# A change to a kernel

A Trainium2 kernel in Tile. Each change is traced through the code before it is run; then its result is given, and at the end why.

## The inputs

From the reference program:

~~~python
D_MODEL = 1024
BATCH = 1
SEQ = 512
DEPTH = 2
DEC_BATCH = 8
DEC_SEQ = 1
PAST_LEN = 4096
PAGE_SIZE = 128
N_MIXERS = 2
N_POOL_LAYERS = (DEPTH + 1) // 2
N_DN_LAYERS = DEPTH // 2
POOL_WINDOWS = (2, 4, 8, 16)
N_POOL_GROUPS = len(POOL_WINDOWS)
POOL_GD = D_MODEL // N_POOL_GROUPS
POOL_BUF = max(POOL_WINDOWS) - 1
DN_HEAD_DIM = 128
DN_HEADS = D_MODEL // DN_HEAD_DIM
DN_DIM = DN_HEADS * DN_HEAD_DIM
DN_CONV = 4
DN_CHUNK = 64
DT_MIN = 0.001
DT_MAX = 0.1
D_FF = ((8 * D_MODEL // 3 + 127) // 128) * 128
FFN_CONV = 3
NORM_EPS = 1e-6
kernel_name = "hybrid_pool_gdn_convffn_step"
_drawn_inputs = setup_inputs
def setup_inputs(seed: int = 0) -> dict:
    key = jax.random.key(seed)
    ks = jax.random.split(key, 22)
    f32 = jnp.float32
    def nrm(k, shape, s):
        return jax.random.normal(k, shape, f32) * s
    dn_in_cols = 4 * DN_DIM + 2 * DN_HEADS
    dt = jnp.exp(jax.random.uniform(ks[10], (N_DN_LAYERS, DN_HEADS), f32)
                 * (math.log(DT_MAX) - math.log(DT_MIN)) + math.log(DT_MIN))
    return {
        'x_prompt': nrm(ks[0], (BATCH, SEQ, D_MODEL), 1.0),
        'x_sample': nrm(ks[1], (DEC_BATCH, DEC_SEQ, D_MODEL), 1.0),
        'state_pool_buf': nrm(ks[2], (N_POOL_LAYERS, DEC_BATCH, POOL_BUF, D_MODEL), 1.0),
        'state_dn_conv': nrm(ks[3], (N_DN_LAYERS, DEC_BATCH, DN_CONV - 1, 3 * DN_DIM), 1.0),
        'state_dn_ssm': nrm(ks[4], (N_DN_LAYERS, DEC_BATCH, DN_HEADS, DN_HEAD_DIM, DN_HEAD_DIM), DN_HEAD_DIM ** -0.5),
        'state_ffn_conv': nrm(ks[5], (DEPTH, DEC_BATCH, FFN_CONV - 1, 2 * D_FF), 1.0),
        'norm1_w': 1.0 + nrm(ks[6], (DEPTH, D_MODEL), 0.02),
        'norm2_w': 1.0 + nrm(ks[7], (DEPTH, D_MODEL), 0.02),
        'final_norm_w': 1.0 + nrm(ks[8], (D_MODEL,), 0.02),
        'pool_w': nrm(ks[9], (N_POOL_LAYERS, N_POOL_GROUPS, POOL_GD, POOL_GD), POOL_GD ** -0.5),
        'pool_scale': 1.0 + nrm(ks[11], (N_POOL_LAYERS, D_MODEL), 0.1),
        'dn_w_in': nrm(ks[12], (N_DN_LAYERS, D_MODEL, dn_in_cols), D_MODEL ** -0.5),
        'dn_conv_w': nrm(ks[13], (N_DN_LAYERS, DN_CONV, 3 * DN_DIM), DN_CONV ** -0.5),
        'dn_a_log': jnp.log(jax.random.uniform(ks[14], (N_DN_LAYERS, DN_HEADS), f32, 1.0, 16.0)),
        'dn_dt_bias': dt + jnp.log(-jnp.expm1(-dt)),
        'dn_o_norm_w': 1.0 + nrm(ks[15], (N_DN_LAYERS, DN_HEAD_DIM), 0.02),
        'dn_w_out': nrm(ks[16], (N_DN_LAYERS, DN_DIM, D_MODEL), DN_DIM ** -0.5),
        'ffn_w_up': nrm(ks[17], (DEPTH, D_MODEL, 2 * D_FF), D_MODEL ** -0.5),
        'ffn_conv_w': nrm(ks[18], (DEPTH, FFN_CONV, 2 * D_FF), FFN_CONV ** -0.5),
        'ffn_conv_b': nrm(ks[19], (DEPTH, 2 * D_FF), 0.01),
        'ffn_w_down': nrm(ks[20], (DEPTH, D_FF, D_MODEL), D_FF ** -0.5),
    }
def setup_inputs(seed=0):
    import zlib
    import numpy as np
    out = dict(_drawn_inputs(seed))
    spreads = {}
    factors = {'final_norm_w': 2.919, 'dn_o_norm_w': 7.219, 'ffn_conv_b': 6.524}
    for name, (base, spread) in spreads.items():
        noise = np.random.default_rng([zlib.crc32(name.encode()), seed]).standard_normal(out[name].shape)
        drawn = base * np.exp(spread * noise) if base else spread * noise
        out[name] = __import__('jax').numpy.asarray(drawn.astype(out[name].dtype))
    for name, factor in factors.items():
        out[name] = (out[name] * factor).astype(out[name].dtype)
    return out
~~~

## The kernel

This version passes the check below. Parts that the changes do not touch are left out, as marked.

~~~python
from contextlib import ExitStack
import concourse.bass as bass
from concourse import mybir
from concourse.masks import make_identity
F32 = mybir.dt.float32
F32R = mybir.dt.float32r
AF = mybir.ActivationFunctionType
ALU = mybir.AluOpType
AX = mybir.AxisListType
PSUM = bass.MemoryType.PSUM
DRAM = bass.MemoryType.DRAM
T, B = 512, 8
NT = T + B
HS = (slice(0, 256), slice(256, NT))
HP = (slice(256, 512), slice(512, 776))
FP = slice(256, 776)
D, KD = 1024, 8
FF, KF = 2816, 22
NE = 2 * KF
NH, NCH = 8, 4
KQ = 6
NTC, TAIL = 5, 60
EPS = 1e-6
AHEAD = 2
PX = 4
PN = 0.3
PO = 0.75
PE_, PH, PL, PS = 1, 0.6, 0.5, 0.8
DOWN = ((0, 8), (8, 15), (15, 22))
GATES = (0, 1, 1, 6)
# ... lines 31 to 36 stand in the diff
for _p in range(NH // 2):
    _z = 24 + sum(GATES[:_p])
    DN_ORDER += [8 + 2 * _p, 2 * _p, 9 + 2 * _p, 1 + 2 * _p, 16 + 2 * _p, 17 + 2 * _p] + list(range(_z, _z + GATES[_p]))
V_N1, V_N2, V_NF, V_PS = 0, 16, 32, 40
V_DC, V_FC, V_FB, V_ON, NV = 48, 144, 408, 496, 497
class Clock:
    def __init__(self):
        self.at = {}
# ... lines 45 to 50 stand in the diff
        base = ap.offset
        if len(dims) and dims[0][0]:
            base %= dims[0][0]
        end = base + 1 + sum(abs(s) * (n - 1) for s, n in dims[1:])
        if ap.space == PSUM:
            return base // 512 * 512, (end + 511) // 512 * 512
        return base, end
    def ready(self, ap, write=False, pe=False):
        m = self.mem.get(ap.tensor.name)
        if m is None:
            return 0.0
        lo, hi = self._hull(ap)
        t = m[0]
        for a, b, w, r in m[1]:
            if a < hi and lo < b:
                t = max(t, 0.0 if pe else w, r if write else 0.0)
        return t
    def _touch(self, ap, t, write):
        m = self.mem.setdefault(ap.tensor.name, [0.0, []])
        lo, hi = self._hull(ap)
        for e in m[1]:
            if e[0] == lo and e[1] == hi:
                e[2 if write else 3] = max(t, e[2 if write else 3])
                return
        m[1].append([lo, hi, t if write else 0.0, 0.0 if write else t])
# ... lines 76 to 82 stand in the diff
            t = max(t, self.ready(x) + lag)
# ... lines 84 to 89 stand in the diff
        for x in outs:
            self._touch(x, end + extra, True)
def _n(ap):
    n = 1
    for s in ap.shape[1:]:
        n *= s
    return n
class Engine:
    def __init__(self, clock, raw, name):
        self.c, self.raw, self.name = clock, raw, name
    def __getattr__(self, op):
        f = getattr(self.raw, op)
        def call(*a, **k):
            r = f(*a, **k)
            self._note(op, a, k)
            return r
        return call
    def _note(self, op, a, k):
        is_ap = lambda x: hasattr(x, "tensor") and hasattr(x, "ap")
        args = list(a) + [v for key, v in k.items() if key not in ("out", "accum_out")]
        outs = [k[x] for x in ("out", "accum_out") if x in k]
# ... lines 111 to 117 stand in the diff
            self.c.dma[0] = t + 0.48
            self.c.dma[1] = max(t + 1.1, self.c.dma[1]) + 4 * outs[0].shape[0] * n / 3.6e5
            self.c.at[name] = t
            cost = 0.06
            extra = self.c.dma[1] + 0.9 - t
        elif name == "PE":
# ... lines 124 to 141 stand in the diff
                cost += 1.28
        elif name == "POOL":
            if k.get("op") == ALU.pow:
                cost = 0.3 + 0.164 * n
            elif op == "tensor_copy":
# ... lines 147 to 166 stand in the diff
    def tile(self, shape, dtype, name, tag=None, bufs=1):
        t = self.raw.tile(shape, dtype, tag=tag or name, name=name, bufs=bufs)
        s = self.tags.setdefault(tag or name, [])
        n = t[:].tensor.name
        if len(s) < bufs:
            s.append(n)
        else:
            self.c.mem[n] = [self.c.last(s.pop(0)), []]
            s.append(n)
        return t
    def free_at(self, tag, bufs):
        s = self.tags.get(tag, [])
        return 0.0 if len(s) < bufs else self.c.last(s[0])
class Background:
    def __init__(self, clock):
        self.c, self.tasks, self.seq = clock, [], 0
        self.ahead = 0.5
    def add(self, gen, prio=0):
        self.seq += 1
        self.tasks.append([prio, self.seq, gen, ((), None, None)])
        self.tasks.sort(key=lambda x: x[:2])
    def _when(self, need):
        aps, eng, cond = need
        if cond is not None and not cond():
            return None
        t = 0.0
        for x in aps:
            t = max(t, (x() if callable(x) else self.c.ready(x) + (0.27 if eng is None else 0.1)))
        if callable(eng):
            t = max(t, eng())
        elif eng is not None:
            t = max(t, self.c.at.get(eng, 0.0) - self.ahead)
        return t
    def step(self):
        now = self.c.at.get("PE", 0.0)
        for e in self.tasks:
            t = self._when(e[3])
            if t is not None and t <= now:
                try:
                    e[3] = next(e[2])
                except StopIteration:
                    self.tasks.remove(e)
                return True
        return False
    def run(self):
        while self.step():
            pass
    def until(self, cond):
        while not cond():
            if not self.step():
                ts = [t for t in (self._when(e[3]) for e in self.tasks) if t is not None]
                assert ts, "nothing can go on"
                self.c.at["PE"] = max(self.c.at["PE"], min(ts))
    def drain(self):
        self.until(lambda: not self.tasks)
    def settle(self, t):
        while self.c.at["PE"] < t:
            if not self.step():
                self.c.at["PE"] = min([t] + [x for x in (self._when(e[3]) for e in self.tasks) if x is not None])
class Weights:
    def __init__(self, E, raw, hi, lo, chunks):
        self.E, self.raw_p, self.hi_p, self.lo_p = E, raw, hi, lo
        self.chunks = chunks
        self.raw, self.hi, self.lo = {}, {}, {}
        self.nd = self.nh = self.nl = self.nt = 0
    def load(self):
        if self.nd < len(self.chunks) and self.nd < self.nl + 2:
            src, n = self.chunks[self.nd]
            t = self.raw_p.tile([128, 1024], F32, "wr", bufs=2)
            self.E["SP"].dma_start(out=t[:, :n], in_=src)
            self.raw[self.nd] = t
            self.nd += 1
    def adv_hi(self):
        i = self.nh
        if i < len(self.chunks) and i < self.nt + 3 and i < self.nd:
            n = self.chunks[i][1]
            t = self.hi_p.tile([128, 1024], F32R, "wh", bufs=3)
            self.E["ACT"].copy(t[:, :n], self.raw[i][:, :n])
            self.hi[i] = t
            self.nh += 1
    def adv_lo(self, eng="DVE"):
        i = self.nl
        if i < self.nh:
            n = self.chunks[i][1]
            raw, hi = self.raw.pop(i)[:, :n], self.hi[i][:, :n]
            if n == 256:
                raw, hi = (x.rearrange("p (k x) -> p k x", k=KD)[:, :, 16:32] for x in (raw, hi))
                lo = hi
# ... lines 255 to 257 left out
            self.E[eng].tensor_tensor(out=lo, in0=raw, in1=hi.bitcast(F32), op=ALU.subtract)
# ... lines 259 to 263 left out
    def peek(self, ahead=0):
# ... lines 265 to 269 left out
        return self.hi[i], self.lo.get(i)
    def done(self):
        self.hi.pop(self.nt)
        self.lo.pop(self.nt, None)
        self.nt += 1
def body(tc, a, o):
    nc = tc.nc
    c = Clock()
    E = {"DVE": Engine(c, nc.vector, "DVE"), "ACT": Engine(c, nc.scalar, "ACT"), "POOL": Engine(c, nc.gpsimd, "POOL"),
         "PE": Engine(c, nc.tensor, "PE"), "SP": Engine(c, nc.sync, "SP")}
# ... lines 280 to 287 left out
def _emit(tc, nc, clk, E, P, a, o):
    V, S, G, PE, SP = (E[k] for k in ("DVE", "ACT", "POOL", "PE", "SP"))
    cst, tr, psa, dram = (P[k] for k in ("cst", "tr", "psa", "dram"))
    class scope:
        def __init__(self, name, **k):
            self.cm = tc.tile_pool(name=name, bufs=1, reuse_waits="tile", **k)
        def __enter__(self):
            return Pool(clk, self.cm.__enter__())
# ... lines 296 to 301 left out
    def aux(name="aux"):
        k = min((k for k in banks if banks[k] is None), key=bank_at)
        banks[k] = (psd["p"] if k == "r3" else psa).tile([128, 512], F32, name, tag=k, bufs=1)[:]
        return banks[k]
    def give(p):
        k, = (k for k in banks if banks[k] is p)
        banks[k] = None
    aux_ok = lambda: None in banks.values()
    aux_free = lambda: min(bank_at(k) for k in banks if banks[k] is None)
    bc = lambda v, shape, axis: v.unsqueeze(axis).broadcast_to(shape)
# ... lines 312 to 329 left out
    for l in range(2):
        for e in range(NE):
            chunks.append((a["up"][l, e], 1024))
        for m in range(KD):
            for k0, k1 in DOWN:
                chunks.append((a["down"][l, m, :, k0 * 128:k1 * 128], (k1 - k0) * 128))
        if l == 0:
            chunks.append((a["dn_ab"], 256))
            for n in DN_ORDER:
                chunks.append((a["dn_in"][n], 1024))
            for m in range(KD):
                chunks.append((a["dn_out"][m], 1024))
    W = Weights(E, P["wr"], P["wh"], P["wl"], chunks)
    bg = Background(clk)
    def mm3(out, wh, wl, xh, xl, first, last):
        PE.matmul(out, wl, xh, start=first, stop=False)
        bg.run()
        PE.matmul(out, wh, xl, start=False, stop=False)
        bg.run()
        PE.matmul(out, wh, xh, start=False, stop=last)
        bg.run()
# ... lines 351 to 354 left out
    def act_table(name):
        if clk.table != TABLES[name]:
            nc.scalar.preload_act_table_set(name)
            clk.table = TABLES[name]
            clk.at["ACT"] = clk.at.get("ACT", 0.0) + 1.28
# ... lines 360 to 375 left out
    class Resid:
        def __init__(self, x, wcol, r8, spill=None):
# ... lines 378 to 380 left out
            if wcol is not None:
# ... lines 382 to 386 left out
        def flush(self):
            if self.pend is not None:
# ... lines 389 to 391 left out
        def post(self, m, s, ps, scale=None, defer=False):
            x = self.x[:, m, s]
            if scale is None:
# ... lines 395 to 397 left out
            if self.wcol is not None:
# ... lines 399 to 404 left out
            if self.spill is not None:
# ... lines 406 to 409 left out
            else:
                if s.start == 0 or self.sq is None:
# ... lines 412 to 416 left out
        def scaled(self, m, s):
            if self.wcol is None:
                S.activation(out=self.x[:, m, s], in_=self.x[:, m, s], func=AF.Copy, scale=col(V_NF + m))
        def fold(self, j):
            self.folded.append(j)
            s = FULL if j is None else HS[j]
# ... lines 423 to 429 left out
    def up_tile(res, klast=None, halves=None, mid=None):
        wh, wl = W.peek()
        if halves is None:
# ... lines 433 to 435 left out
        if klast is not None:
            order = [x for x in order if x[1] not in klast] + [x for x in order if x[1] in klast]
        seen = [0, 0]
        for j, k in order:
# ... lines 440 to 442 left out
            bg.run()
            if mid is not None and j == 0 and seen[0] == KD:
                mid()
        W.done()
        return ps if mid is None else None
# ... lines 448 to 468 left out
    def pool_mixer(pm, x, res, buf):
        xt = pm.tile([128, NTC, D], F32, "xt")
        rows = [128] * (NTC - 1) + [TAIL]
        outs = [slice(0, 128)] + [slice(128 + 113 * i, min(241 + 113 * i, T)) for i in range(NTC - 1)]
# ... lines 473 to 502 left out
        for i, t in enumerate(band):
# ... lines 504 to 508 left out
            for base, cm, step in ((0, -1, 1), (w - 1, 1, -1)):
                G.affine_select(out=t, in_=t, pattern=[[step, 128]], compare_op=ALU.is_ge, fill=0.0, base=base, channel_multiplier=cm)
# ... lines 511 to 546 left out
        for k in range(4, 8):
            pst.append(psa.tile([128, 512], F32, "ps_w", tag=("aux1", "aux0", "scan1", "scan0")[k - 4])[:])
        def diffs(c, ks=range(KD)):
            p, n = slice(0, rows[c]), outs[c].stop - outs[c].start
            for k in ks:
                b = band[k // 2][p, 0:128] if c == 0 else band[k // 2][p, 15:15 + n]
                PE.matmul(pst[k][:, outs[c]], xt[p, c, k * 128:k * 128 + 128], b, start=True, stop=True)
# ... lines 554 to 565 left out
        def take(k, eng):
            w = col(V_N1 + k)
            if eng is S:
# ... lines 569 to 602 left out
        W.adv_lo("POOL")
# ... lines 604 to 611 left out
        W.adv_lo("POOL")
# ... lines 613 to 644 left out
    def ffn(l, res, buf, mk, half0):
        rstd = res.rstd
        with scope(f"ff{l}") as fp:
# ... lines 648 to 650 left out
            if buf is None:
# ... lines 652 to 663 left out
            for e in range(NE):
# ... lines 665 to 672 left out
                if pend is not None:
# ... lines 674 to 713 left out
            for j in range(2):
                ps = psa.tile([128, 512], F32, "ps_d", tag=f"scan{j}")[:, 0:HS[j].stop - HS[j].start]
                for i, (k0, k1) in enumerate(DOWN):
                    down(ps, *parts[i], j, k0, k1)
                    if j == 1:
# ... lines 719 to 722 left out
                        elif i == 1:
# ... lines 724 to 730 left out
    def t_state(fp):
        items = [(h, slice(4 * i, 4 * i + 4)) for h in range(NH) for i in range(2)]
        tiles = []
        def load():
# ... lines 735 to 738 left out
            tiles.append((s0, ub))
        load()
        for i, (h, q) in enumerate(items):
            s0, ub = tiles[i]
            yield [s0[:]], "POOL", None
# ... lines 744 to 747 left out
            yield [ub[:]], "POOL", None
            G.tensor_tensor(out=ub, in0=ub, in1=bc(kpa[:, h, q], [128, 4, 128], 2), op=ALU.mult)
            yield [], "POOL", None
            G.tensor_tensor(out=s0, in0=s0, in1=ub, op=ALU.add)
            yield [lambda: clk.ready(s0[:]) + 1.0], None, None
# ... lines 753 to 784 left out
    def delta_in(res, dp, oz, oz1, r8):
        rstd = res.rstd
        tok = [slice(c * 128, c * 128 + 128) for c in range(NCH)]
        small = lambda name, shape: dp.tile(shape, F32, name)
# ... lines 789 to 831 left out
        def t_ab():
            yield [abf[:], aux_free], None, aux_ok
# ... lines 834 to 852 left out
            if clk.table != TABLES["natural_log_exp_and_others"]:
# ... lines 854 to 875 left out
            yield [g[:], aux_free], None, aux_ok
# ... lines 877 to 884 left out
            yield [lg[:], aux_free], None, aux_ok
# ... lines 886 to 909 left out
            yield [eg[:], aux_free], None, aux_ok
# ... lines 911 to 930 left out
        bufs = {"em": 4, "kq": KQ, "U": 4, "kd": 4, "vn": 4, "vt": 4}
        free = dict(bufs, leaf=1, lvl=1, sample=1, vf=2)
        done = {k: set() for k in ("em", "kq", "head", "v", "lev", "nk", "z", "ks", "vs", "o", "so", "split", "scan")}
        is_done = lambda kind, h: (lambda: h in done[kind])
        can = lambda kind, n=1: (lambda: free[kind] >= n)
        both = lambda *f: (lambda: all(x() for x in f))
        def alloc(kind, shape=(128, NCH, 128)):
            return dp.tile(list(shape), F32, kind, bufs=bufs[kind])
# ... lines 939 to 941 left out
        def main_take(kind):
            bg.until(can(kind))
# ... lines 944 to 950 left out
        def t_em(pair, gcT=None):
            hh = (2 * pair, 2 * pair + 1)
            if gcT is not None:
                take("em", 2)
                for h in hh:
                    em[h] = alloc("em")
                    yield [gcT[:], aux_free], None, aux_ok
# ... lines 958 to 968 left out
            yield [gdr[:], lambda: dp.free_at("em", bufs["em"])], None, both(lambda: "gc" in flags, can("em", 2))
# ... lines 970 to 977 left out
                                           op0=ALU.subtract, op1=ALU.min)
            yield [em[hh[1]][:]], "ACT", lambda: "ln" in flags
            em_exp(hh)
        def t_head(h):
            yield [], None, both(is_done("kq", h), can("kd"), lambda: "eg" in flags)
            take("kd")
            for i in (0, 1):
                yield [kq[h][:, i, :], aux_free], None, aux_ok
                pt = aux("pt")
                for c in range(NCH):
                    PE.transpose(pt[:, tok[c]], kq[h][:, i, tok[c]], ident)
                n2 = dp.tile([128, NCH], F32, "n2", bufs=4)
                if i == 0:
                    kd[h] = alloc("kd")
                for c in range(NCH):
                    yield [pt[:, tok[c]]], "ACT", None
                    jk = dp.tile([128, 128], F32, "jk")
                    S.activation(out=jk, in_=pt[:, tok[c]], func=AF.Square, accum_out=n2[:, c:c + 1])
                    if i == 0:
                        S.activation(out=kd[h][:, c, :], in_=pt[:, tok[c]], func=AF.Copy, scale=ekd[:, hc(c, h)])
                give(pt)
                yield [n2[:]], "DVE", None
                if i == 0:
                    V.tensor_scalar(out=n2, in0=n2, scalar1=EPS, scalar2=None, op0=ALU.add)
                    bg.add(t_nk(h, n2), 2)
                    r = dp.tile([128, NCH], F32, "n2r", bufs=2)
                    V.reciprocal(out=r, in_=n2)
                    V.tensor_tensor(out=sc_s[:, h, :], in0=r, in1=beta[:, 0:4, h], op=ALU.mult)
                else:
                    V.tensor_scalar(out=epsq[:, h, :], in0=n2, scalar1=EPS, scalar2=EPS * 128.0, op0=ALU.add, op1=ALU.mult)
            yield [edr[:]], None, both(lambda: "er" in flags, can("vn"))
            take("vn")
            vn[h] = alloc("vn")
            SP.dma_start(out=vn[h], in_=edr[:].rearrange("(c h) i -> h c i", h=8)[h].unsqueeze(0).broadcast_to([128, NCH, 128]))
            yield [], None, both(is_done("em", h), can("U"))
            take("U")
            U[h] = alloc("U")
            for c2 in range(2):
                yield [kq[h][:], aux_free], None, aux_ok
                pk = aux("pk")
                for q in range(2):
                    c = 2 * c2 + q
                    PE.matmul(pk[:, q * 256:q * 256 + 256], kq[h][:, 0, tok[c]], kq[h][:, :, tok[c]], start=True, stop=True)
                for q in range(2):
                    c = 2 * c2 + q
                    yield [pk[:, q * 256:q * 256 + 256], em[h][:, c, :], sc_s[:, h, :]], "DVE", None
                    V.scalar_tensor_tensor(out=U[h][:, c, :], in0=pk[:, q * 256:q * 256 + 128], scalar=sc_s[:, h, c:c + 1],
                                           in1=em[h][:, c, :], op0=ALU.mult, op1=ALU.mult)
                yield [], "DVE", None
                V.tensor_tensor(out=em[h][:, 2 * c2:2 * c2 + 2, :], in0=em[h][:, 2 * c2:2 * c2 + 2, :],
                                in1=pk[:].rearrange("p (q x) -> p q x", q=2)[:, :, 128:], op=ALU.mult)
                give(pk)
            yield [vn[h][:]], "DVE", None
            V.tensor_tensor(out=kq[h][:, 1, 0:T], in0=kq[h][:, 1, 0:T], in1=vn[h][:].rearrange("p c x -> p (c x)"), op=ALU.mult)
            done["head"].add(h)
        def t_nk(h, n2):
            yield [n2[:]], "POOL", None
            G.tensor_tensor(out=nk[:, h, :], in0=n2, in1=half[:, 0:NCH], op=ALU.pow)
            done["nk"].add(h)
        def t_v(h):
            yield [], None, both(lambda: h in vf, is_done("head", h), is_done("nk", h))
            yield [vf[h][:], nk[:, h, :], aux_free], None, aux_ok
            pt = aux("pt")
            for c in range(NCH):
                PE.transpose(pt[:, tok[c]], vf[h][:, tok[c]], ident)
            free["vf"] += 1
            for c in range(NCH):
                yield [pt[:, tok[c]]], "ACT", None
                S.activation(out=vn[h][:, c, :], in_=pt[:, tok[c]], func=AF.Copy, scale=nk[:, h, c:c + 1])
            give(pt)
            done["v"].add(h)
        def t_leaf(pair):
            hh = (2 * pair, 2 * pair + 1)
            yield [], None, both(is_done("head", hh[0]), is_done("head", hh[1]), can("leaf"))
            take("leaf")
            uc = dp.tile([128, 32, 8], F32, "uc")
            for i, h in enumerate(hh):
                for b in range(4):
                    p = slice(32 * b, 32 * b + 32)
                    yield [U[h][:]], "ACT", None
# ... lines 1058 to 1064 stand in the diff
                i0 = j // 4
                n = 8 - i0
                yield [L[:], x[:]] if j == 31 else [], "POOL", None
                t = dp.tile([128, 8, 32], F32, "lt")
                G.tensor_tensor(out=t[:, i0:, 0:j], in0=bc(L[:, j, 0:j], [128, n, j], 1),
                                in1=bc(x[:, i0:, j], [128, n, j], 2), op=ALU.mult)
                G.tensor_tensor(out=x[:, i0:, 0:j], in0=x[:, i0:, 0:j], in1=t[:, i0:, 0:j], op=ALU.subtract)
            yield [x[:]], "DVE", can("lvl")
            take("lvl")
            vr = dp.tile([128, 8, 4, 8], F32, "lvr", tag="uc")
            V.transpose(out=vr[:].rearrange("p a r x -> p (a r x)"), in_=x[:].rearrange("p a b -> p (a b)"))
            vc = dp.tile([128, 8, 32], F32, "lvc")
            S.copy(vc[:].rearrange("p x (a r) -> p a r x", r=4), vr)
            yield [vc[:]], "DVE", None
            wc = dp.tile([128, 8, 32], F32, "lwc")
            V.transpose(out=wc[:].rearrange("p a b -> p (a b)"), in_=vc[:].rearrange("p a b -> p (a b)"))
# ... lines 1081 to 1086 stand in the diff
            v = dp.tile([128, 2, NCH, 128], F32, "vt", bufs=bufs["vt"] // 2)
            wy = dp.tile([128, 4 * NCH, 64], F32, "wy", tag="lL")
            w11, y2 = wy[:64, 0:2 * NCH], wy[:, 2 * NCH:]
            ysb = y2[:, :, 0:32]
            vv = v[:].rearrange("p h c x -> p (h c) x")
            N2 = 2 * NCH
            pv = lambda t, s, n: t[s, 0:N2 * n].rearrange("p (c x) -> p c x", c=N2)
            u = lambda q: U[hh[q // NCH]][:, q % NCH, :]
            yield [], "POOL", None
# ... lines 1096 to 1114 stand in the diff
            for i in (0, 2):
# ... lines 1116 to 1121 stand in the diff
                V.tensor_copy(w11[p, :, p], wc[p])
            s1 = slice(32, 64)
            yield [p2[:]], "ACT", None
            S.activation(out=w11[s1, :, 0:32], in_=pv(p2, s1, 32), func=AF.Copy, scale=-1.0)
            yield [v[:]], "ACT", None
            for i in (2, 0):
# ... lines 1128 to 1138 stand in the diff
                p = slice(32 * b, 32 * b + 32)
                V.tensor_copy(vv[p, :, p], vc[p])
# ... lines 1141 to 1150 stand in the diff
            for i, h in enumerate(hh):
                vt[h] = v[:, i]
                done["lev"].add(h)
        outs = set()
        def t_scan(h):
            yield [], None, both(is_done("lev", h), is_done("v", h), lambda: h < 2 or h - 2 in done["o"])
            slot = h % 2
            ot = dp.tile([128, NCH, 128], F32, f"ot{slot}")
            ms = dp.tile([128, NCH], F32, f"ms{slot}")
            st_ = None
            for c in range(NCH):
                yield [st_[:] if c else vt[h], lambda: psa.free_at(f"scan{slot}", 1)], None, None
                p = psa.tile([128, 3, 128], F32, "p_s", tag=f"scan{slot}")
                if c:
                    PE.matmul(p[:, 0, :], kq[h][:, 0, tok[c]], st_, start=True, stop=True)
                    yield [p[:, 0, :]], "DVE", None
                    rho = dp.tile([128, 128], F32, f"rho{slot}")
                    V.scalar_tensor_tensor(out=rho, in0=p[:, 0, :], scalar=negc[:, hc(c, h)], in1=vn[h][:, c, :],
                                           op0=ALU.mult, op1=ALU.add)
                    rho = rho[:]
                else:
                    rho = vn[h][:, 0, :]
                yield [rho], None, None
                PE.matmul(p[:, 1, :], vt[h][:, c, :], rho, start=True, stop=True)
                yield [p[:, 1, :]], "ACT", None
                ut = dp.tile([128, 128], F32, f"ut{slot}", bufs=2)
                S.activation(out=ut, in_=p[:, 1, :], func=AF.Copy, scale=sc_s[:, h, c:c + 1])
                yield [ut[:]], None, None
                PE.matmul(p[:, 2, :], kd[h][:, c, :], ut, start=True, stop=True)
                bg.add(t_out(h, c, ut, st_, ot, ms), PO)
                yield [p[:, 2, :]], "DVE", None
                sn = dp.tile([128, 128], F32, f"S{slot}", bufs=2)
                if c:
                    V.scalar_tensor_tensor(out=sn, in0=st_, scalar=egl[:, hc(c, h)], in1=p[:, 2, :], op0=ALU.mult, op1=ALU.add)
                else:
                    V.tensor_copy(sn, p[:, 2, :])
                st_ = sn
            SP.dma_start(out=o["dns_p"][h], in_=st_)
            for k in ("kd", "vn", "vt"):
                free[k] += 1
            bg.add(t_norm(h, ot, ms), PN)
            done["scan"].add(h)
        def t_out(h, c, ut, st_, ot, ms):
            yield [ut[:], aux_free], None, both(aux_ok, lambda: c == 0 or (h, c - 1) in outs)
            p = aux("po")
            if c:
                PE.matmul(p[:, 0:128], kq[h][:, 1, tok[c]], st_, start=True, stop=False)
            PE.matmul(p[:, 0:128], em[h][:, c, :], ut, start=(c == 0), stop=True)
            if c == NCH - 1:
                free["em"] += 1
                free["kq"] += 1
            yield [p[:, 0:128]], "ACT", None
            S.copy(ot[:, c, :], p[:, 0:128])
            jk = dp.tile([128, 128], F32, "jk")
            S.activation(out=jk, in_=p[:, 0:128], func=AF.Square, accum_out=ms[:, c:c + 1])
            give(p)
            outs.add((h, c))
        def t_norm(h, ot, ms):
            yield [ms[:]], "DVE", lambda: (h, NCH - 1) in outs
            V.scalar_tensor_tensor(out=ms, in0=ms, scalar=1.0 / 128, in1=epsq[:, h, :], op0=ALU.mult, op1=ALU.add)
            yield [ms[:]], "POOL", None
            G.tensor_tensor(out=ms, in0=ms, in1=half[:, 4:4 + NCH], op=ALU.pow)
            yield [ms[:]], "DVE", None
            V.tensor_tensor(out=ot, in0=ot, in1=bc(ms[:], [128, NCH, 128], 2), op=ALU.mult)
            yield [ot[:], aux_free], None, aux_ok
            pt = aux("pt")
            for c in range(NCH):
                PE.transpose(pt[:, tok[c]], ot[:, c, :], ident)
            yield [pt[:], oz[:, h, 0:T]], "DVE", None
            give(pt)
            if h in done["z"]:
                V.scalar_tensor_tensor(out=oz[:, h, 0:T], in0=pt, scalar=col(V_ON), in1=oz[:, h, 0:T], op0=ALU.mult, op1=ALU.mult)
            else:
                V.tensor_scalar(out=oz[:, h, 0:T], in0=pt, scalar1=col(V_ON), scalar2=None, op0=ALU.mult)
            done["o"].add(h)
        def t_split(h):
            yield [], None, both(is_done("o", h), is_done("z", h), is_done("so", h), lambda: h < len(ol))
            yield [oz[:, h, :]], "ACT", None
            S.copy(oh[h], oz[:, h, :])
            V.tensor_tensor(out=ol[h], in0=oz[:, h, :], in1=oh[h].bitcast(F32), op=ALU.subtract)
            done["split"].add(h)
        def rsqrt_rows(p, n, c, mul, add):
# ... lines 1233 to 1235 left out
            yield [r[:]], "POOL", None
# ... lines 1237 to 1241 left out
        def t_sample(pair):
            hh = (2 * pair, 2 * pair + 1)
            hs2 = slice(2 * pair, 2 * pair + 2)
            yield [], None, both(lambda: "sc" in flags, is_done("ks", hh[0]), is_done("ks", hh[1]), can("sample"))
# ... lines 1246 to 1257 left out
            yield [sq[:], pr[:], aux_free], "DVE", aux_ok
# ... lines 1259 to 1264 left out
            yield [s0[:], aux_free], None, aux_ok
            p = aux("p_q")
            for i in range(2):
                if i:
                    yield [lambda: clk.last(s0[:].tensor.name)], None, None
# ... lines 1270 to 1278 left out
            yield [d, sx, aux_free], None, aux_ok
# ... lines 1280 to 1307 left out
            yield [t2[:], aux_free], "DVE", aux_ok
# ... lines 1309 to 1315 left out
            yield [d, aux_free], "DVE", aux_ok
# ... lines 1317 to 1331 left out
        def t_post(i, n, halves, dst_ap, fin, pre):
            yield [halves[0], rstd[:]], "DVE", lambda: (i < 2 or i - 2 in read) and (i < 3 or i - 3 in posted)
            hb = hbuf()
            for j in range(2):
                if j:
                    yield [lambda: clk.ready(halves[1]) + 0.1], "DVE", lambda: i in emitted
# ... lines 1338 to 1356 left out
            elif n - 24 not in done["o"]:
# ... lines 1358 to 1367 left out
        def t_hi():
            while W.nh < last:
                yield [lambda: clk.ready(W.raw[W.nh][:]) + 0.1], "ACT", lambda: W.nh < min(W.nt + 3, W.nd)
                W.adv_hi()
        def t_lo():
            def when():
                return min(clk.at["POOL"], clk.at["DVE"]) - bg.ahead
            while W.nl < last:
                yield [lambda: clk.ready(W.hi[W.nl][:]) + 0.1], when, lambda: W.nl < W.nh
                W.adv_lo("POOL" if clk.at["POOL"] + LO_POOL <= clk.at["DVE"] else "DVE")
# ... lines 1378 to 1384 left out
        def tile_(n, dst_ap, fin, pre=None):
# ... lines 1386 to 1389 left out
            bg.settle(max([psd["p"].free_at(f"r{ring[0]}", 1)] + [clk.ready(w[:]) for w in W.peek()]) + 0.27)
# ... lines 1391 to 1399 left out
        for pair in range(NH // 2):
# ... lines 1401 to 1418 left out
            for h in hh:
# ... lines 1420 to 1427 left out
                tile_(16 + h, get, fin, can("vf"))
            for h in range(sum(GATES[:pair]), sum(GATES[:pair + 1])):
# ... lines 1430 to 1438 left out
        for m in range(2):
            bg.until(lambda: W.nl > W.nt + m)
            if m:
                bg.until(lambda: banks["r3"] is None)
                del banks["r3"]
            early.append(([dense_half(2 * m + j, j) for j in range(2)], NH - 2))
        for m, k in [(m, k) for ks in (range(AHEAD), range(AHEAD, NH - 2)) for m in range(2) for k in ks]:
# ... lines 1446 to 1448 left out
            bg.run()
# ... lines 1450 to 1459 left out
    def final(r, j):
        r.stat(j, j == 0)
        n = HS[j].stop - HS[j].start
        for eng, k0, k1 in FINAL:
            x = x2[:, k0:k1, HS[j]]
            eng = E[eng]
            eng.tensor_tensor(out=x, in0=x, in1=bc(r.rstd[:, HS[j]], [128, k1 - k0, n], 1), op=ALU.mult)
# ... lines 1467 to 1490 left out
    tiles = lambda w, k: w.reshape(k, 128, -1, 128).transpose(2, 1, 0, 3)
# ... lines 1492 to 1521 left out
def kernel(**inputs):
# ... lines 1523 to 1527 left out
    a = {k: nc.dram_tensor("in_" + k, v.shape, F32, kind="ExternalInput").ap() for k, v in arrays.items()}
# ... lines 1529 to 1533 left out
~~~

## The check

Each version is built for the chip and then run in the instruction-level simulator with its race detector on. The run must end, and the outputs must be finite and agree with the reference within bounds. A version can fail by a data race, a semaphore race, a deadlock, NaN or inf, wrong values, a read of memory that it has not written, or a refusal by the build. The simulator fills memory that was never written with NaN and refuses most reads of bytes that still belong to an earlier tile. Tile gives a tile its slot at its first write; tiles of one tag take their slots in the order in which the code first writes them, while other ready work may be reordered; a deadlock over slots is found when the kernel is built.

## Change 1, to the kernel above

~~~diff
--- before.py
+++ after.py
@@ -31,6 +31,7 @@
 DN_ORDER = []
 FINAL = (("DVE", 0, 1), ("POOL", 6, 8), ("DVE", 1, 3), ("DVE", 3, 6))
 FINAL_OUT = ((0, 1), (1, 3), (6, 8), (3, 6))
+HELD = 0.7
 LO_POOL = -0.5
 WARM = 12
 TABLES = {"exp_and_others": 0, "natural_log": 5, "natural_log_exp_and_others": 6}
@@ -45,6 +46,9 @@
         self.mem = {}
         self.table = None
         self.dma = [0.0, 0.0]
+        self.busy = []
+        self.step = None
+        self.lite = 0.0
     @staticmethod
     def _hull(ap):
         dims = list(ap.ap)
@@ -76,7 +80,7 @@
     def last(self, name):
         m = self.mem.get(name)
         return 0.0 if m is None else max([m[0]] + [max(e[2], e[3]) for e in m[1]])
-    def run(self, eng, cost, ins, outs, extra=0.0):
+    def run(self, eng, cost, ins, outs, extra=0.0, hold=False):
         t = self.at.get(eng, 0.0)
         lag = (0.27 if cost < 0.15 else 0.38) if eng == "PE" else 0.13
         for x in ins:
@@ -84,6 +88,20 @@
         for x in outs:
             t = max(t, self.ready(x, True, eng == "PE") + 0.03)
         end = t + cost
+        if eng == "POOL":
+            for a, b in self.busy[-24:]:
+                if a < end and t < b:
+                    end += HELD * (min(b, end) - max(a, t))
+            self.step = (t, end, outs)
+        elif hold:
+            self.busy.append((t, end))
+            if self.step is not None and t < self.step[1] and self.step[0] < end:
+                a, b, o = self.step
+                late = b + HELD * (min(b, end) - max(a, t))
+                self.step = (a, late, o)
+                self.at["POOL"] = late
+                for x in o:
+                    self._touch(x, late, True)
         self.at[eng] = end
         for x in ins:
             self._touch(x, end + (extra if eng != "PE" else 0.0), False)
@@ -111,7 +129,7 @@
         if "out" not in k:
             outs.append(args.pop(0))
         ins = [x for x in args if is_ap(x)]
-        n, name, extra = _n(outs[0]), self.name, 0.0
+        n, name, extra, hold = _n(outs[0]), self.name, 0.0, False
         psum = any(x.space == PSUM for x in ins)
         if op == "dma_start":
             t = max([self.c.at.get(name, 0.0), self.c.dma[0]] + [self.c.ready(x) for x in ins] + [self.c.ready(x, True) for x in outs])
@@ -124,18 +142,25 @@
             if op == "transpose":
                 cost = 0.109
             elif k.get("rhs", a[2] if len(a) > 2 else None).dtype == F32R:
-                cost = (n / 2400.0 + 0.0025) * (1 if _n(ins[0]) > 32 else 0.25)
+                cost = n * 0.000457 + 0.0012
             else:
                 kk, mm = ins[0].shape[0], _n(ins[0])
-                cost = max(4 * n / 2400.0, mm / 600.0) * (0.75 if kk == 64 else 0.6 if kk < 64 else 0.28 if mm <= 32 else 1)
+                if kk == 64:
+                    cost = 0.117
+                elif kk == 32 and mm == 32 and n == 32:
+                    cost = 0.063
+                else:
+                    cost = max(n * 0.001692, 0.224) * (0.32 if mm <= 32 and n > 32 else 1)
             extra = 0.06
         elif name == "ACT":
             func = k.get("func")
-            cost = (0.05 if psum else 0.095) + n / 1200.0
+            cost = (0.05 if psum else 0.1) + n / 1200.0
             if any(_n(x) == 1 for x in ins if x is not ins[0]):
                 cost += 0.09
             if "accum_out" in k:
                 cost += 0.09
+            if outs[0].shape[0] <= 64 and n >= 128:
+                cost += 0.12 if psum else 0.24
             s = {AF.Silu: 18, AF.Exp: 0, AF.Ln: 5}.get(func)
             if s is not None and s != self.c.table and not (self.c.table == 6 and s in (0, 5)):
                 self.c.table = s
@@ -147,20 +172,26 @@
                 cost = 0.12 + 0.0034 * n
             elif op == "memset":
                 cost = 0.04 + 0.0008 * n
+            elif n < 256:
+                cost = 0.19 + 0.0018 * n
             else:
                 cost = 0.15 + 0.0022 * n
         else:
             if op == "reciprocal":
-                cost = 0.07 + 0.0062 * n
+                cost = 0.18 + 0.0062 * n
             elif op == "tensor_reduce":
                 cost = 0.07 + 0.00104 * _n(ins[0])
             elif op == "scalar_tensor_tensor":
-                cost = 0.13 + 0.00104 * n
+                cost = (0.13 + 0.00104 * n) if psum else (0.18 + 0.00115 * n)
             elif op in ("tensor_scalar", "tensor_copy") and not psum:
                 cost = 0.07 + 0.00052 * n
+                if op == "tensor_copy" and outs[0].shape[0] == 32:
+                    cost = 0.3
             else:
                 cost = 0.07 + 0.00104 * n
-        self.c.run(name, cost, ins, outs, extra)
+            cost = max(cost, 0.13)
+            hold = n >= 256 and not psum and sum(_n(x) >= n for x in ins) >= 2
+        self.c.run(name, cost, ins, outs, extra, hold)
 class Pool:
     def __init__(self, clock, raw):
         self.c, self.raw, self.tags = clock, raw, {}
@@ -1058,7 +1089,7 @@
                     S.copy(uc[p].rearrange("p i x -> p x i")[:, 4 * i:4 * i + 4], U[h][p, :, 32 * b:32 * b + 32])
             x = dp.tile([128, 8, 32], F32, "lx")
             G.tensor_copy(x, xi)
-            yield [uc[:], x[:]], "DVE", None
+            yield [uc[:], x[:]], "DVE", can("lvl")
             L = dp.tile([128, 32, 32], F32, "lL")
             V.transpose(out=L, in_=bc(uc[:], [128, 32, 4, 8], 2))
             for j in range(31, 0, -1):
@@ -1081,6 +1112,8 @@
             free["leaf"] += 1
             yield from levels(hh, vc, wc)
             free["lvl"] += 1
+        def lite(t0):
+            clk.lite = 2 * clk.at["PE"] - t0
         def levels(hh, vc, wc):
             yield [], None, can("vt", 2)
             take("vt", 2)
@@ -1096,19 +1129,22 @@
             G.memset(w11, 0.0)
             yield [], "POOL", None
             G.memset(v, 0.0)
-            yield [wc, aux_free], None, aux_ok
+            yield [wc, aux_free, lambda: clk.lite], None, aux_ok
             p1 = aux("p1")
+            t0 = clk.at["PE"]
             for i in (0, 2):
                 s0, s1 = slice(32 * i, 32 * i + 32), slice(32 * i + 32, 32 * i + 64)
                 for q in range(N2):
                     PE.matmul(p1[s1, q * 32:q * 32 + 32], u(q)[s0, s1], wc[s0, q, :], start=True, stop=True)
+            lite(t0)
             yield [p1[:]], "ACT", None
             for i in (0, 2):
                 s1 = slice(32 * i + 32, 32 * i + 64)
                 S.copy(ysb[s1], pv(p1, s1, 32))
             give(p1)
-            yield [ysb, aux_free], None, aux_ok
+            yield [ysb, aux_free, lambda: clk.lite], None, aux_ok
             p2 = aux("p2")
+            t0 = clk.at["PE"]
             s1 = slice(32, 64)
             for q in range(N2):
                 PE.matmul(p2[s1, q * 32:q * 32 + 32], vc[s1, q, :], ysb[s1, q, :], start=True, stop=True)
@@ -1116,6 +1152,7 @@
                 s0, s1 = slice(32 * i, 32 * i + 32), slice(32 * i + 32, 32 * i + 64)
                 for q in range(N2):
                     PE.matmul(p2[s0, q * 32:q * 32 + 32], ysb[s1, q, :], vc[s1, q, :], start=True, stop=True)
+            lite(t0)
             yield [w11], "DVE", None
             for b in range(2):
                 p = slice(32 * b, 32 * b + 32)
@@ -1128,11 +1165,13 @@
                 s0, s1 = slice(32 * i, 32 * i + 32), slice(32 * i + 32, 32 * i + 64)
                 S.activation(out=vv[s0, :, s1], in_=pv(p2, s0, 32), func=AF.Copy, scale=-1.0)
             give(p2)
-            yield [w11, aux_free], None, aux_ok
+            yield [w11, aux_free, lambda: clk.lite], None, aux_ok
             p3 = aux("p3")
+            t0 = clk.at["PE"]
             lo, hi = slice(0, 64), slice(64, 128)
             for q in range(N2):
                 PE.matmul(p3[hi, q * 64:q * 64 + 64], u(q)[lo, hi], w11[:, q, :], start=True, stop=True)
+            lite(t0)
             free["U"] += 2
             yield [], "DVE", None
             for b in (2, 3, 0, 1):
@@ -1141,10 +1180,12 @@
             yield [p3[:]], "ACT", None
             S.copy(y2[hi], pv(p3, hi, 64))
             give(p3)
-            yield [y2, v[hi], aux_free], None, aux_ok
+            yield [y2, v[hi], aux_free, lambda: clk.lite], None, aux_ok
             p4 = aux("p4")
+            t0 = clk.at["PE"]
             for q in range(N2):
                 PE.matmul(p4[lo, q * 64:q * 64 + 64], y2[hi, q, :], vv[hi, q, hi], start=True, stop=True)
+            lite(t0)
             yield [p4[:]], "ACT", None
             S.activation(out=vv[lo, :, hi], in_=pv(p4, lo, 64), func=AF.Copy, scale=-1.0)
             give(p4)
~~~

### Trace

1. Hunks in order.
 - `HELD = 0.7`: a host constant.
 - `Clock.__init__`: `busy`, `step`, `lite`, all host values.
 - `Clock.run`: a `hold` argument and a stretch of POOL time; touches `at["POOL"]` and `mem` times.
 - `Engine._note`: new cost numbers for PE, ACT, POOL and DVE, and the `hold` flag.
 - `t_leaf`: the yield before tile `L` (tag `lL`, one slot) gains `can("lvl")`.
 - `lite(t0)`: a new local function.
 - `levels`: four yields gain `lambda: clk.lite`; each of the p1, p2, p3, p4 matmul groups is bracketed by `t0 = clk.at["PE"]` and `lite(t0)`. Aux PSUM banks are touched only through the clock's times, which decide when one is taken and which free one `aux` picks.
 - No `E[...]` instruction, shape, dtype, tag or `bufs` value is altered.

2. Do the new names clash? All of `Clock` is visible: its methods are `_hull`, `ready`, `_touch`, `last`, `run`. The attribute `self.step` hides nothing there, since `def step` belongs to `Background`. `clk.lite` is an attribute, while `lite` is a function beside `levels` in `delta_in`; a lambda reading `clk.lite` cannot meet the function. `levels` runs only when its generator is stepped, and `lite` is defined immediately before it. Closed.

3. Does the `hold` plumbing run on every path? `n, name, extra, hold = _n(outs[0]), self.name, 0.0, False` has four values for four names. The DMA, PE, ACT and POOL branches leave `hold` False. `cost = max(cost, 0.13)` and `hold = n >= 256 and ...` are indented inside the DVE `else`, where `psum` and `ins` are already set. The call passes six arguments and the signature takes six. A caller elsewhere with the old arity gets the default. Closed.

4. Can the POOL stretch break the clock? On a POOL operation from 10.0 to 10.5 with a busy interval (10.2, 10.6), `end` becomes 10.5 + 0.7·0.3 = 10.71. The loop reads at most 24 intervals and each adds a finite amount. On a DVE hold, `late = b + HELD * (...)` is at least `b`, because the guard makes the overlap positive. `self.step` is initialised to None and the guard tests that. The three-tuple is unpacked into three names, and `o` is the list of output APs that `_touch` accepts. Times remain finite and only rise. This models the port lock between VectorE and GpSimd that the Trainium skill's SBUF page describes, but only as an estimate.

5. Does a wrong estimate reach data? `Background.step` uses times only to choose which generator goes on. Data readiness on the chip comes from the dependencies of emitted accesses, for which semaphores are generated. The open question is therefore emission order: counters and flags must still permit only sound orders. The next steps test the order of tags.

6. `L` and `wy` share `lL`, with one slot. In pair 0, `t_leaf` takes leaf (1 to 0), passes `can("lvl")` with lvl = 1, writes `L`, runs j = 31 down to 1, then takes lvl (1 to 0). After `wc` it does `free["leaf"] += 1` and enters `levels`, which writes `wy`. Pair 1 may now take leaf and write `uc` and `x`, but stops before `L` until pair 0 executes `free["lvl"] += 1`. The tag order is L0, wy0, L1, wy1, and so on. wy0's last reader is the p4 matmul, emitted before lvl is released. L1's slot wait therefore points to emitted work. The order is stricter than before.

7. Can the new gate block itself? The yield tests lvl without taking it; the later `yield [x[:]], "DVE", can("lvl")` and `take("lvl")` follow. Only a holder of the single leaf token reaches `take("lvl")`, so lvl cannot be stolen between the tests. Pair 1 finds it free at both, and pair 3 does as well.

8. Can a holder of lvl wait on the leaf that waits for lvl? `levels` waits on `can("vt", 2)`, aux banks and times. vt starts at 4: pairs 0 and 1 take all four, and pair 2 needs the scans of heads 0 and 1. Those need `lev` and `v` of their own heads plus `h - 2 in done["o"]`; none names a later leaf. For `v`, the head needs `vf`, `head` and `nk`. The main loop waits for kq with KQ = 6: pair 3 needs frees from `t_out` of heads 0 and 1, which follow from levels of pair 0. U has 4: heads of pair 2 wait for `free["U"] += 2` in levels of pair 0, after p3. Each edge goes to an earlier pair. No cycle.

9. Do other one-slot tiles held by the waiting leaf block the earlier `levels`? `uc` of pair 1 shares its tag with `vr`, but vr of pair 0 was read by `S.copy(vc...)` before leaf was freed. `lx` of pair 0 was last read by the transpose into `vr`. `lvc` and `lwc` of pair 0 are still read in `levels`, but pair 1 writes them after `take("lvl")`. Nothing in pair 0's levels needs a slot that pair 1 holds. Closed.

10. Does `clk.lite` stall the host scheduler? With t0 = 100.0 and 16 p1 matmuls at 0.063, PE ends near 101.0 and `lite` gives about 102.0. A levels yield then has t at least 102.0. `_when` calls callables and takes the maximum. `step` skips the task while now is less; `until` moves PE to the minimum of the finite times when nothing steps, and `settle` moves to that minimum or its target. The value is set only after a group, so it is not pushed on while a task waits. The initial 0.0 lets p1 of pair 0 pass. `drain` progresses in the same way.

11. Are banks still paired? Each changed yield comes before its `aux(...)`, with `aux_ok` retained as the condition and no yield between the condition's test and `aux`. Each `lite` call follows the matmuls and does not yield. `give(p1)` to `give(p4)` stand after the consumers. The pairing of `aux` and `give` and the PSUM groups are unchanged; every one of these matmuls uses `start=True, stop=True`.

12. Could shifted costs expose a lagging reader? `n2` has four slots and `t_nk` has low priority, so a slow POOL estimate may emit the `pow` after the fifth `n2` is created. That `pow` reads only the already written `n2` and `half`; if it is ready work that can go ahead, no cycle forms through it. `S{slot}` has two slots: the third state may precede `t_out` of c = 1 in emission. That output needs `ut`, the old state, kq, em and an aux bank, while `(h, c - 1) in outs` keeps outputs in order, so no later output owns the bank ahead of it. The next head in the slot waits for `done["o"]`, which needs all four outputs.

13. Weights: `load` stays behind `nl + 2`, `adv_hi` behind `nt + 3`, `adv_lo` behind `nh`. Counters, not times, bound the slots. The choice of POOL or DVE for lo uses times, but both are issued the same subtraction on SBUF. `tile_`'s body is partly left out, so its exact wait cannot be traced; nothing in it is edited.

14. Weighing: no operand, memory or arithmetic changes. The riskiest new access is `L` behind `can("lvl")`, closed by `free["lvl"] += 1` after `levels` with no dependency back to the waiting leaf. The residual risk is an unseen slot cycle under the new emission order. The forecast is a pass.

Verdict before the run: it passes the check (chance of passing: 88 in 100).

### Result

The version passed the check. It also gave the right result on a Trainium2 chip.

## Why change 1 passed

A near version deadlocked:

~~~text
DeadlockException: Deadlock detected!
Tile lL_6196 (needed by I-6197, InstStreamTranspose from kernel.py::121) is waiting for a slot of tag 'lL' (without tag= or offset=, a tile's tag is its name) of pool 'dn' (bufs=1); all of that tag's slots are held by wy_6097.
Tile wr_6376 (needed by I-6377, InstDMACopy from kernel.py::121) is waiting for a slot of tag 'wr' (without tag= or offset=, a tile's tag is its name) of pool 'wr' (bufs=2); all of that tag's slots are held by wr_6024, wr_6132.
If the tiles on a line above must be live at the same time, raise bufs= for their tag or give some of them another tag.
  line 1571, in kernel: with tile.TileContext(nc) as tc:
~~~

From that version to this one:

~~~diff
--- before.py
+++ after.py
@@ -1090,5 +1090,5 @@
             x = dp.tile([128, 8, 32], F32, "lx")
             G.tensor_copy(x, xi)
-            yield [uc[:], x[:]], "DVE", None
+            yield [uc[:], x[:]], "DVE", can("lvl")
             L = dp.tile([128, 32, 32], F32, "lL")
             V.transpose(out=L, in_=bc(uc[:], [128, 32, 4, 8], 2))
~~~

The easiest place to break is the one-slot tag `lL`, shared by `L` and by `wy`, which is created with `tag="lL"`. `t_leaf` does `free["leaf"] += 1` before `yield from levels(...)`, so the next pair may start its leaf while `wy` is still in use. `levels` yields several times after first writing `wy`: it copies into `w11`, fills `y2` and runs the p3 and p4 matmuls.

The near version differs only in the condition: `None` where this version has `can("lvl")`. Its message shows `lL_6196`, needed by an `InstStreamTranspose`, waiting while `wy_6097` holds the slot. The next leaf's `V.transpose(out=L...)` had thus been placed after the first write of `wy`, and `wy` could not be released. Likely remaining accesses of `wy`, such as DVE copies into `w11` or the matmuls, stood behind that transpose or behind weight work. The `wr` line shows that loading was stuck too, but the message does not name the link.

With `can("lvl")`, the transpose is emitted only after `free["lvl"] += 1`, which follows all of `levels`, including p4. Every access of `wy` then precedes the next `L`. The rule is that a slot's release needs all its accessors, so they must not depend on the tile waiting for that slot. That is how Tile frees a slot; the message itself names only the holder and the waiter.

The trace in hindsight. Step 6 decided it: the order L0, wy0, L1 with wy0's accesses emitted before the lvl release. Steps 7 and 8 checked that the gate cannot block itself.

Step 12 overreaches in "no later output owns the bank ahead of it": `(h, c - 1) in outs` orders one head's outputs only, while heads in both scan slots share the aux banks. Its "ready work that can go ahead" for the `pow` is a guess; the pass settles it for this emission order alone. Step 13 leaves part of `tile_` unseen and says so.

The recounted figures hold: 16 p1 matmuls at 0.063 give 101.008, and `lite` gives 102.016; the POOL example gives 10.71.

To carry over. When a change retimes or gates generators that share a one-slot tag, check that every access of the current tile is emitted before the next tile's first write, and that the gate's release needs nothing from the generator waiting on it.
